# Attention-times-V regrouped: transposed probabilities gathered in shared tiles, wider PV matmuls per key block, zero-padded compressed V, and on-chip buffers re-budgeted

A Trainium2 kernel in Tile, reviewed for correctness before it was run.

## The reference

~~~python
import math
import jax, jax.numpy as jnp
from jax import lax
import numpy as np
D_MODEL = 1024
BATCH = 1
SEQ = 512
DEPTH = 1
HEAD_DIM = 64
D_MIX = D_MODEL
A_HEADS = D_MIX // 2 // HEAD_DIM
A_KV = A_HEADS // 4
B_HEADS = D_MIX // 2 // HEAD_DIM
B_KV = B_HEADS // 4
D_A = A_HEADS * HEAD_DIM
D_B = B_HEADS * HEAD_DIM
KV_A = A_KV * HEAD_DIM
KV_B = B_KV * HEAD_DIM
N_HEADS_TOTAL = A_HEADS + B_HEADS
SWA_WINDOW = 128
ATTN_BLOCK = 128
CMP_LEN = 32
CMP_STRIDE = 16
CMP_HIDDEN = 256
SEL_LEN = 64
SEL_TOPK = 16
NSA_WINDOW = 512
NSA_Q_CHUNK = 32
N_NSA_BRANCHES = 3
N_BUCKETS = 32
MAX_DISTANCE = 128
FORCE_BONUS = 1e4
EPS = 1e-6
PROJ_SIZES = (D_A, KV_A, KV_A, D_A,
              D_B, KV_B, KV_B, KV_B, KV_B, KV_B, KV_B, D_B, B_HEADS * N_NSA_BRANCHES)
D_PROJ = sum(PROJ_SIZES)
kernel_name = "hybrid_swa_sink_nsa_adaln_block"
def _split_points():
    pts, acc = [], 0
    for s in PROJ_SIZES[:-1]:
        acc += s
        pts.append(acc)
    return pts
def rms_norm(x, gain):
    xf = x.astype(jnp.float32)
    y = xf * lax.rsqrt(jnp.mean(xf * xf, -1, keepdims=True) + EPS)
    return (y * gain.astype(jnp.float32)).astype(x.dtype)
def qk_norm(t, gain):
    tf = t.astype(jnp.float32)
    return tf * lax.rsqrt(jnp.mean(tf * tf, -1, keepdims=True) + EPS) * gain.astype(jnp.float32)
def t5_bucket(dist):
    n = jnp.maximum(dist, 0)
    max_exact = N_BUCKETS // 2
    nf = jnp.maximum(n, 1).astype(jnp.float32)
    large = max_exact + (jnp.log(nf / max_exact) / math.log(MAX_DISTANCE / max_exact)
                         * (N_BUCKETS - max_exact)).astype(jnp.int32)
    large = jnp.minimum(large, N_BUCKETS - 1)
    return jnp.where(n < max_exact, n, large)
def masked_softmax(logits, mask, sink=None):
    z = jnp.where(mask, logits, -jnp.inf)
    m = jnp.max(z, -1, keepdims=True)
    if sink is not None:
        m = jnp.maximum(m, sink)
    m = jnp.where(jnp.isfinite(m), m, 0.0)
    e = jnp.where(mask, jnp.exp(z - m), 0.0)
    denom = jnp.sum(e, -1, keepdims=True)
    if sink is not None:
        denom = denom + jnp.exp(sink - m)
    return e / jnp.maximum(denom, 1e-30)
def banded_gqa(q, k, v, window, head_bias, sinks):
    Bn, S, H, D = q.shape
    G = k.shape[2]
    R = H // G
    nblk = S // ATTN_BLOCK
    span = window + ATTN_BLOCK
    kp = jnp.pad(k.astype(jnp.float32), ((0, 0), (window, 0), (0, 0), (0, 0)))
    vp = jnp.pad(v.astype(jnp.float32), ((0, 0), (window, 0), (0, 0), (0, 0)))
    qb = q.reshape(Bn, nblk, ATTN_BLOCK, G, R, D).transpose(1, 0, 2, 3, 4, 5)
    hb = head_bias.astype(jnp.float32)
    sink = None if sinks is None else sinks.astype(jnp.float32).reshape(G, R, 1, 1)
    q_off = jnp.arange(ATTN_BLOCK)
    k_off = jnp.arange(span)
    def block(args):
        qi, i = args
        start = i * ATTN_BLOCK
        kb = lax.dynamic_slice_in_dim(kp, start, span, axis=1)
        vb = lax.dynamic_slice_in_dim(vp, start, span, axis=1)
        t = start + q_off
        s = start - window + k_off
        dist = t[:, None] - s[None, :]
        mask = (dist >= 0) & (dist < window) & (s[None, :] >= 0)
        bias = hb[t5_bucket(dist)].reshape(ATTN_BLOCK, span, G, R).transpose(2, 3, 0, 1)
        logits = jnp.einsum('btgrd,bsgd->bgrts', qi, kb) + bias
        p = masked_softmax(logits, mask, sink)
        return jnp.einsum('bgrts,bsgd->btgrd', p, vb)
    out = lax.map(block, (qb, jnp.arange(nblk)))
    return out.transpose(1, 0, 2, 3, 4, 5).reshape(Bn, S, H, D)
def compress_blocks(t, pos, w1, w2):
    Bn, S, G, D = t.shape
    nc = (S - CMP_LEN) // CMP_STRIDE + 1
    idx = jnp.arange(nc)[:, None] * CMP_STRIDE + jnp.arange(CMP_LEN)[None, :]
    blocks = t[:, idx] + pos[None, None, :, None, :]
    flat = blocks.transpose(0, 1, 3, 2, 4).reshape(Bn, nc, G, CMP_LEN * D)
    return jax.nn.silu(flat @ w1) @ w2
def nsa_cmp_sel(q, k_cmp, v_cmp, k_sel, v_sel, head_bias):
    Bn, S, H, D = q.shape
    G = k_sel.shape[2]
    R = H // G
    nc = k_cmp.shape[1]
    ns = S // SEL_LEN
    topk = min(SEL_TOPK, ns)
    qc_len = NSA_Q_CHUNK
    nch = S // qc_len
    kc = k_cmp.astype(jnp.float32)
    vc = v_cmp.astype(jnp.float32)
    ks_b = k_sel.astype(jnp.float32).reshape(Bn, ns, SEL_LEN, G, D).transpose(0, 3, 1, 2, 4)
    vs_b = v_sel.astype(jnp.float32).reshape(Bn, ns, SEL_LEN, G, D).transpose(0, 3, 1, 2, 4)
    c_lo = jnp.arange(nc) * CMP_STRIDE
    c_end = c_lo + CMP_LEN - 1
    s_lo = jnp.arange(ns) * SEL_LEN
    overlap = jnp.clip(jnp.minimum(c_lo[:, None] + CMP_LEN, s_lo[None, :] + SEL_LEN)
                       - jnp.maximum(c_lo[:, None], s_lo[None, :]), 0, None).astype(jnp.float32) / CMP_LEN
    tbl = head_bias.astype(jnp.float32).reshape(N_BUCKETS, G, R).transpose(1, 0, 2)
    g_idx = jnp.arange(G)[None, :, None, None]
    blk = jnp.arange(ns)
    gather = jax.vmap(jax.vmap(lambda kb, ix: kb[ix]))
    qch = q.reshape(Bn, nch, qc_len, G, R, D).transpose(1, 0, 2, 3, 4, 5)
    def chunk(args):
        qi, i = args
        t = i * qc_len + jnp.arange(qc_len)
        logits_c = jnp.einsum('btgrd,bngd->bgrtn', qi, kc)
        p_c = masked_softmax(logits_c, c_end[None, :] <= t[:, None])
        o_cmp = jnp.einsum('bgrtn,bngd->btgrd', p_c, vc)
        imp = jnp.einsum('bgrtn,nj->bgtj', p_c, overlap)
        cur = t // SEL_LEN
        valid = blk[None, :] <= cur[:, None]
        forced = (blk[None, :] == 0) | (blk[None, :] == cur[:, None]) | (blk[None, :] == cur[:, None] - 1)
        score = jnp.where(valid, imp + jnp.where(forced, FORCE_BONUS, 0.0), -jnp.inf)
        _, sel = lax.top_k(score, topk)
        kg = gather(ks_b, sel).reshape(Bn, G, qc_len, topk * SEL_LEN, D)
        vg = gather(vs_b, sel).reshape(Bn, G, qc_len, topk * SEL_LEN, D)
        spos = (sel[..., None] * SEL_LEN + jnp.arange(SEL_LEN)).reshape(Bn, G, qc_len, topk * SEL_LEN)
        dist = t[None, None, :, None] - spos
        bias = tbl[g_idx, t5_bucket(dist)].transpose(0, 1, 4, 2, 3)
        logits_s = jnp.einsum('btgrd,bgtld->bgrtl', qi, kg) + bias
        p_s = masked_softmax(logits_s, (dist >= 0)[:, :, None])
        o_sel = jnp.einsum('bgrtl,bgtld->btgrd', p_s, vg)
        return o_cmp, o_sel
    o_cmp, o_sel = lax.map(chunk, (qch, jnp.arange(nch)))
    o_cmp = o_cmp.transpose(1, 0, 2, 3, 4, 5).reshape(Bn, S, H, D)
    o_sel = o_sel.transpose(1, 0, 2, 3, 4, 5).reshape(Bn, S, H, D)
    return o_cmp, o_sel
def hybrid_layer(x, c, w_ada, b_ada, norm_gain, w_in, b_nsa_gate, q_gain_a, k_gain_a, sinks,
                 q_gain_b, k_gain_cmp, k_gain_sel, k_gain_win, cmp_pos_k, cmp_pos_v,
                 w_cmp_k1, w_cmp_k2, w_cmp_v1, w_cmp_v2, w_out, rel_bias):
    Bn, S, _ = x.shape
    qscale = HEAD_DIM ** -0.5
    mod = jax.nn.silu(c) @ w_ada + b_ada
    shift, scale, gate = jnp.split(mod, 3, axis=-1)
    h = rms_norm(x, norm_gain) * (1 + scale[:, None, :]) + shift[:, None, :]
    proj = h @ w_in
    (q_a, k_a, v_a, z_a, q_b, kc, vc, ks, vs, kw, vw, z_b, g_b) = jnp.split(proj, _split_points(), axis=-1)
    heads = lambda t, n: t.reshape(Bn, S, n, HEAD_DIM)
    qa = qk_norm(heads(q_a, A_HEADS), q_gain_a) * qscale
    ka = qk_norm(heads(k_a, A_KV), k_gain_a)
    o_a = banded_gqa(qa, ka, heads(v_a, A_KV), SWA_WINDOW, rel_bias[:, :A_HEADS], sinks)
    bias_b = rel_bias[:, A_HEADS:]
    qb = qk_norm(heads(q_b, B_HEADS), q_gain_b) * qscale
    k_cmp = qk_norm(compress_blocks(heads(kc, B_KV), cmp_pos_k, w_cmp_k1, w_cmp_k2), k_gain_cmp)
    v_cmp = compress_blocks(heads(vc, B_KV), cmp_pos_v, w_cmp_v1, w_cmp_v2)
    k_sel = qk_norm(heads(ks, B_KV), k_gain_sel)
    k_win = qk_norm(heads(kw, B_KV), k_gain_win)
    o_cmp, o_sel = nsa_cmp_sel(qb, k_cmp, v_cmp, k_sel, heads(vs, B_KV), bias_b)
    o_win = banded_gqa(qb, k_win, heads(vw, B_KV), NSA_WINDOW, bias_b, None)
    gb = jax.nn.sigmoid((g_b + b_nsa_gate).astype(jnp.float32)).reshape(Bn, S, B_HEADS, N_NSA_BRANCHES, 1)
    o_b = gb[..., 0, :] * o_cmp + gb[..., 1, :] * o_sel + gb[..., 2, :] * o_win
    y = jnp.concatenate([o_a.reshape(Bn, S, D_A) * jax.nn.silu(z_a.astype(jnp.float32)),
                         o_b.reshape(Bn, S, D_B) * jax.nn.silu(z_b.astype(jnp.float32))], axis=-1)
    out = y.astype(x.dtype) @ w_out
    return x + gate[:, None, :] * out
def setup_inputs(seed: int = 0) -> dict:
    key = jax.random.key(seed)
    ks = jax.random.split(key, 24)
    nrm = lambda k, shape, s: jax.random.normal(k, shape, jnp.float32) * s
    gain = lambda k, shape: 1.0 + 0.1 * jax.random.normal(k, shape, jnp.float32)
    L = DEPTH
    return {
        "x": nrm(ks[0], (BATCH, SEQ, D_MODEL), 1.0),
        "c": nrm(ks[1], (BATCH, D_MODEL), 1.0),
        "w_ada": nrm(ks[2], (L, D_MODEL, 3 * D_MODEL), 0.5 * D_MODEL ** -0.5),
        "b_ada": nrm(ks[3], (L, 3 * D_MODEL), 0.01),
        "norm_gain": gain(ks[4], (L, D_MODEL)),
        "w_in": nrm(ks[5], (L, D_MODEL, D_PROJ), D_MODEL ** -0.5),
        "b_nsa_gate": nrm(ks[6], (L, B_HEADS * N_NSA_BRANCHES), 0.1),
        "q_gain_a": gain(ks[7], (L, HEAD_DIM)),
        "k_gain_a": gain(ks[8], (L, HEAD_DIM)),
        "sinks": nrm(ks[9], (L, A_HEADS), 1.0),
        "q_gain_b": gain(ks[10], (L, HEAD_DIM)),
        "k_gain_cmp": gain(ks[11], (L, HEAD_DIM)),
        "k_gain_sel": gain(ks[12], (L, HEAD_DIM)),
        "k_gain_win": gain(ks[13], (L, HEAD_DIM)),
        "cmp_pos_k": nrm(ks[14], (L, CMP_LEN, HEAD_DIM), 0.5),
        "cmp_pos_v": nrm(ks[15], (L, CMP_LEN, HEAD_DIM), 0.5),
        "w_cmp_k1": nrm(ks[16], (L, CMP_LEN * HEAD_DIM, CMP_HIDDEN), (CMP_LEN * HEAD_DIM) ** -0.5),
        "w_cmp_k2": nrm(ks[17], (L, CMP_HIDDEN, HEAD_DIM), CMP_HIDDEN ** -0.5),
        "w_cmp_v1": nrm(ks[18], (L, CMP_LEN * HEAD_DIM, CMP_HIDDEN), (CMP_LEN * HEAD_DIM) ** -0.5),
        "w_cmp_v2": nrm(ks[19], (L, CMP_HIDDEN, HEAD_DIM), CMP_HIDDEN ** -0.5),
        "w_out": nrm(ks[20], (L, D_MIX, D_MODEL), D_MIX ** -0.5),
        "rel_bias": nrm(ks[21], (N_BUCKETS, N_HEADS_TOTAL), 0.5),
    }
def reference(x, c, w_ada, b_ada, norm_gain, w_in, b_nsa_gate, q_gain_a, k_gain_a, sinks,
              q_gain_b, k_gain_cmp, k_gain_sel, k_gain_win, cmp_pos_k, cmp_pos_v,
              w_cmp_k1, w_cmp_k2, w_cmp_v1, w_cmp_v2, w_out, rel_bias):
    for l in range(DEPTH):
        x = hybrid_layer(x, c, w_ada[l], b_ada[l], norm_gain[l], w_in[l], b_nsa_gate[l],
                         q_gain_a[l], k_gain_a[l], sinks[l], q_gain_b[l], k_gain_cmp[l],
                         k_gain_sel[l], k_gain_win[l], cmp_pos_k[l], cmp_pos_v[l],
                         w_cmp_k1[l], w_cmp_k2[l], w_cmp_v1[l], w_cmp_v2[l], w_out[l], rel_bias)
    return x
_drawn_inputs = setup_inputs
def setup_inputs(seed=0):
    import zlib
    import numpy as np
    out = dict(_drawn_inputs(seed))
    spreads = {}
    factors = {'b_ada': 8.0,
     'norm_gain': 5.675,
     'b_nsa_gate': 8.0,
     'q_gain_a': 8.0,
     'k_gain_a': 8.0,
     'sinks': 40.15,
     'q_gain_b': 8.0,
     'k_gain_cmp': 8.0,
     'k_gain_sel': 8.0,
     'k_gain_win': 8.0,
     'cmp_pos_k': 8.0,
     'cmp_pos_v': 2.705,
     'w_cmp_k1': 5.355,
     'w_cmp_k2': 5.53,
     'rel_bias': 3.987}
    for name, (base, spread) in spreads.items():
        noise = np.random.default_rng([zlib.crc32(name.encode()), seed]).standard_normal(out[name].shape)
        drawn = base * np.exp(spread * noise) if base else spread * noise
        out[name] = __import__('jax').numpy.asarray(drawn.astype(out[name].dtype))
    for name, factor in factors.items():
        out[name] = (out[name] * factor).astype(out[name].dtype)
    return out
~~~

## The kernel before

This version passed the check below.

Parts that the change does not touch are left out, as marked.

~~~python
from contextlib import ExitStack, contextmanager
import numpy as np
import concourse.bass as bass
import concourse.tile as tile
from concourse import mybir
from concourse._compat import with_exitstack
F32 = mybir.dt.float32
F32R = mybir.dt.float32r
I32 = mybir.dt.int32
BF16 = mybir.dt.bfloat16
AF = mybir.ActivationFunctionType
OP = mybir.AluOpType
AX = mybir.AxisListType
PSUM = bass.MemoryType.PSUM
DRAM = bass.MemoryType.DRAM
S, D, HD, NB = 512, 1024, 64, 4
EPS = 1e-6
BIG = 1e30
MAGIC, NEWTON = 0x5F1FFFF9, (0.703952253, 2.38924456)
BUCKET_STARTS = [0, 1, 2, 3, 4, 5, 6, 7, 8, 9, 10, 11, 12, 13, 14, 15, 16, 19, 21, 24, 27, 31, 35, 40,
                 46, 52, 59, 67, 77, 87, 99, 113]
LINE = 640
GW = 280
AHEAD = 6
NT2 = 38
WAIT_L, WAIT_M = 4, (0, 8)
PER_A, PER_B = 3.6, (3.5, 1.6, 7)
ND = (11, 0, 1, 2)
NR = 4
LW = 4
PE_MOD = (0, 1)
GATE_WAIT = 8
def rev(ap):
    dims = [list(e) for e in ap.ap]
    step, n = dims[-1]
    dims[-1] = [-step, n]
    return bass.AP(tensor=ap.tensor, offset=ap.offset + step * (n - 1), ap=dims)
class Stream:
    def __init__(self, gen):
        self.gen, self.done, self.debt = gen, False, 0.0
    def adv(self, us):
        self.debt += us
        while not self.done and self.debt > 0:
            try:
                self.debt -= next(self.gen)
            except StopIteration:
                self.done = True
    def drain(self):
        self.adv(1e9)
@contextmanager
def in_order(tc, after=(), only=None):
    traced = tc.nc.cur_bb.bb.instructions
    n = len(traced)
    last = dict(after)
    yield last
    info = mybir.DependencyInfo(mybir.DependencyClass.NoSync, mybir.DependencyReason.DATA)
    for i in tc.nc.cur_bb.bb.instructions[n:]:
        if only and i.engine != only:
            continue
        if i.engine in last:
            tc.add_manual_dep(i, last[i.engine].name, info, reason="in_order")
        last[i.engine] = i
@with_exitstack
def hybrid_layer_kernel(ctx, tc, A, out):
    nc = tc.nc
    PE, DVE, ACT, POOL, SP = nc.tensor, nc.vector, nc.scalar, nc.gpsimd, nc.sync
    dram = ctx.enter_context(tc.tile_pool(name="dram", bufs=1, space=DRAM))
    con = ctx.enter_context(tc.tile_pool(name="con", bufs=1))
    t2 = ctx.enter_context(tc.tile_pool(name="t2", bufs=NT2))
    rawp = ctx.enter_context(tc.tile_pool(name="rawp", bufs=5))
    pw = ctx.enter_context(tc.tile_pool(name="pw", bufs=4))
    sm = ctx.enter_context(tc.tile_pool(name="sm", bufs=2))
    def T2(dt, name):
        return t2.tile([128, S], dt, name=name, tag="t2")
    def rsqrt(v, n):
        y = sm.tile([128, n], F32, name="n_y")
        t = sm.tile([128, n], F32, name="n_t")
# ... lines 78 to 80 left out
        DVE.scalar_tensor_tensor(y, t, 0.375 * NEWTON[0] * NEWTON[1], y, op0=OP.add, op1=OP.mult)
        DVE.tensor_tensor(t, y, y, op=OP.mult)
        DVE.scalar_tensor_tensor(t, t, 64.0 / 9.0, v, op0=OP.mult, op1=OP.mult)
        DVE.scalar_tensor_tensor(t, t, -10.0 / 3.0, t, op0=OP.add, op1=OP.mult)
        DVE.scalar_tensor_tensor(y, t, 5.0, y, op0=OP.add, op1=OP.mult)
        return y
    first = con.tile([128, 168], F32, name="first")
    cT, prm, ident = first[:, 0:8], first[:, 8:40], first[:, 40:168]
    rest = con.tile([128, 1216], F32, name="rest")
    sml, anti = rest[:, 0:416], rest[:, 416:544]
    pos = rest[:, 544:576].rearrange("p (a b) -> p a b", a=2)
    w2 = rest[:, 576:832].rearrange("p (a b d) -> p a b d", a=2, b=2)
    cmask = rest[:, 832:960].rearrange("p (a b) -> p a b", a=NB)
    qga, kga, qgb, kgs, kgw, kgc = (sml[:, 64 * i:64 * i + 64] for i in range(6))
    bnsa, sinks = sml[:, 384:408], sml[:, 408:416]
    ident_r = con.tile([128, 128], F32R, name="ident_r")
    ones = con.tile([128, 1], F32, name="ones")
    DVE.memset(ones, 1.0)
    hh = [T2(F32R, f"hh{k}") for k in range(8)]
    hl = [T2(F32R, f"hl{k}") for k in range(8)]
    scb = con.tile([128, D], F32, name="scb")
    gate = con.tile([128, 8], F32, name="gate")
    line_d = dram.tile([2, 8, LINE], F32, name="line_d")
    kg = rest[:, 960:1216].rearrange("p (a d) -> p a d", a=4)
    nsink = con.tile([128, 8], F32, name="nsink")
    sc_col = con.tile([128, 8], F32, name="sc_col")
    prm1 = con.tile([128, 8], F32, name="prm1")
    va = con.tile([128, NB, 128], F32, name="va")
    vs = con.tile([128, NB, 128], F32, name="vs")
    vw = con.tile([128, NB, 128], F32, name="vw")
    gsig = con.tile([128, NB, 24], F32, name="gsig")
    grev = con.tile([128, NB, 24], F32, name="grev")
    raw_order = [(g, h) for g in ("kv_cmp", "kv_sel", "kv_win_g") for h in range(2)]
    raw_order += [(f"cmp{kv}", q) for q in range(4) for kv in range(2)]
    raw_order += [(g, h) for g in ("q_b0", "q_b1", "z_a0", "z_a1", "z_b0", "z_b1", "gate0", "o0", "gate1", "o1",
                                   "gate2", "o2", "gate3", "o3") for h in range(2)]
    raws, pieces, pending = {}, {}, list(raw_order)
    def load_next():
        if pending:
            g, h = pending.pop(0)
            t = rawp.tile([128, 4, GW], F32, name="raw")
            if g[:4] == "gate":
                raws[g, h] = t.rearrange("p a b -> p (a b)")[:, 0:D]
                SP.dma_start(raws[g, h], A["w_gate"][2 * int(g[4]) + h])
                return
            n = A["w_" + g].shape[3]
            SP.dma_start(t[:, :, 0:n], A["w_" + g][h])
            raws[g, h] = t[:, :, 0:n]
    COL = ("kv_cmp", "z_a0", "z_a1", "z_b0", "z_b1", "o0", "o1", "o2", "o3")
# ... lines 130 to 133 left out
    def split(g, p):
        if g in COL:
            src = raws[g, p % 2][:, :, 128 * (p // 2):128 * (p // 2) + 128]
        else:
            src = raws[g, p // 2][:, 2 * (p % 2):2 * (p % 2) + 2, :]
        sh = [src.shape[1], src.shape[2]]
        view = lambda t: t[:, 0:sh[0] * sh[1]].rearrange("p (k n) -> p k n", k=sh[0])
        wh = view(pw.tile([128, 2 * GW], F32R, name="wh"))
        wl = view(pw.tile([128, 2 * GW], F32R, name="wl"))
        ACT.activation(wh, src, AF.Copy)
        DVE.tensor_tensor(wl, src, wh.bitcast(F32), op=OP.subtract)
        pieces[g, p] = (wh, wl)
        if p == 3 or (p == (2 if g in COL else 1)):
            load_next()
    def split_to(g, p, ahead):
        while split_done[0] < min(len(split_list), split_pos[g, p] + ahead + 1):
            n, q = split_list[split_done[0]]
            if not all((n, h) in raws for h in ((0, 1) if n in COL else (q // 2,))):
                break
            split(n, q)
            split_done[0] += 1
    st = ExitStack()
    stp = st.enter_context(tc.tile_pool(name="stp", bufs=1))
    ps_pj = ctx.enter_context(tc.tile_pool(name="ps_pj", bufs=2, space=PSUM))
    spb = st.enter_context(tc.tile_pool(name="spb", bufs=1, space=PSUM))
    xf = stp.tile([128, 168 + NB * D], F32, name="xf")
    xn = xf[:, 168:168 + NB * D].rearrange("p (t d) -> p t d", t=NB)
    xTp = stp.tile([128, 8, S], F32, name="xTp")
    xT = [xTp[:, k] for k in range(8)]
    ada, wst = {}, {}
    ada_ring = stp.tile([128, NR, 2, D], F32, name="ada_ring")
    wst_ring = stp.tile([128, NR, 768], F32, name="wst_ring")
# ... lines 166 to 172 left out
    scz = con.tile([128, 8, 32], F32, name="scz")
    macc, pcs = {}, {}
    AB = con.tile([128, 8, 2], F32, name="AB")
    modt = con.tile([128, 8], F32, name="modt")
    def mod_pe(k):
        pm = ps_pj.tile([128, 512], F32, name="pj")[:, 0:256]
        for e in range(2):
            for c in range(4):
                PE.matmul(pm[32 * c:32 * c + 32, :], scz[:, 4 * e + c, :], ada[k][:, e, 256 * c:256 * c + 256],
                          start=e == 0, stop=e == 1, skip_group_check=True)
            yield
        macc[k] = stp.tile([128, 2, 128], F32, name="macc", bufs=2)
        ACT.activation(macc[k].rearrange("p a b -> p (a b)"), pm, AF.Copy)
    def mod_col(k):
        pc = pcs[k] = ps_pj.tile([128, 512], F32, name="pj")
        for s in range(2):
            PE.matmul(pc[:, s:s + 1], macc[k][:, s, :], ones, start=True, stop=True)
    def mod_ab(k):
        pc = pcs.pop(k)
# ... lines 192 to 200 left out
    pj_q = [spb.tile([128, 512], F32, name=f"sq{tb}") for tb in range(4)]
    pj_kv = [spb.tile([128, 2, 256], F32, name=f"skv{p}") for p in range(2)]
    flat_kv = [t.rearrange("p a b -> p (a b)") for t in pj_kv]
    bl = rawp.tile([128, 4, GW], F32, name="raw").rearrange("p a b -> p (a b)")[:, 0:LINE + 32]
    lsb = con.tile([64, 320], F32, name="lsb")
# ... lines 206 to 210 left out
    def weights_high(k):
        ws[k] = (stp.tile([128, 768], F32R, name="swh", bufs=3), stp.tile([128, 768], F32R, name="swl", bufs=3))
        ACT.activation(ws[k][0], wst[k], AF.Copy)
    def weights_low(k):
        DVE.tensor_tensor(ws[k][1], wst[k], ws[k][0].bitcast(F32), op=OP.subtract)
    def scaled(k, by, parts=(slice(0, S),)):
        y[k] = xT[k]
        for c in parts:
            DVE.tensor_tensor(y[k][:, c], xT[k][:, c], by[:, c], op=OP.mult)
    def h_high(k, parts=(slice(0, S),)):
        hf[k] = T2(F32, "hf")
        for t in (hh[k], hf[k]):
# ... lines 223 to 236 left out
    with in_order(tc) as begun:
        zero = con.tile([128, 512], BF16, name="zero")
# ... lines 239 to 263 left out
        th = con.tile([128, 8], F32, name="th")
# ... lines 265 to 269 left out
        ss = con.tile([128, 8], F32, name="ss")
        sqs = stp.tile([128, D], F32, name="sqs")
        sqd = stp.tile([128, 512], F32, name="sqd")
# ... lines 273 to 285 left out
        sx = con.tile([128, NB], F32, name="sx")
# ... lines 287 to 304 left out
        rbp = ps_pj.tile([128, 512], F32, name="pj")
# ... lines 306 to 317 left out
        rb = stp.tile([128, S], F32, name="rb")
# ... lines 319 to 368 left out
    mp = ctx.enter_context(tc.tile_pool(name="mp", bufs=1))
    qraw = mp.tile([128, NB, 512], F32, name="qraw")
# ... lines 371 to 384 left out
    ps_px = ctx.enter_context(tc.tile_pool(name="ps_px", bufs=1, space=PSUM))
    ps_t = ctx.enter_context(tc.tile_pool(name="ps_t", bufs=2, space=PSUM))
    ps_s = ctx.enter_context(tc.tile_pool(name="ps_s", bufs=2, space=PSUM))
    ps_o = ctx.enter_context(tc.tile_pool(name="ps_o", bufs=1, space=PSUM))
    def W2(name, shape=(128, 512)):
        return mp.tile(list(shape), F32, name=name, tag="w2", bufs=5)
    def PT():
        return ps_t.tile([128, 512], F32, name="pt")
    n_pj = [0]
    def PJ():
        n_pj[0] += 1
        return (ps_px if n_pj[0] % 3 == 0 else ps_pj).tile([128, 512], F32, name="pj")
    def unit_nat(g, tbs, n, bank):
        cost = 3 * max(n, 256) * 0.000425
        for t, tb in enumerate(tbs):
            for k in range(8):
# ... lines 401 to 405 left out
                yield cost
    def unit_col(g, ch, bank, src=(hh, hl), cols=slice(0, S)):
        for k in range(8):
            split_to(g, 2 * ch + k // 4, AHEAD)
# ... lines 410 to 414 left out
    @contextmanager
    def block():
        with in_order(tc, chain, PE.engine) as last:
            yield
# ... lines 419 to 422 left out
    for g in range(2):
        kT[0, g] = mp.tile([128, 2, S], F32R, name=f"kT0{g}")
        kTb[g] = mp.tile([128, 2, 2, S], F32R, name=f"kTb{g}")
        for br in range(2):
            kT[1 + br, g] = kTb[g][:, br]
    def sumsq(dst, src, nblk, on_act):
        sq = W2("sq")[:, 0:nblk * HD]
        if on_act:
# ... lines 431 to 438 left out
    def q_scale(src, rn, heads):
# ... lines 440 to 442 left out
        qc = mp.tile([128, 8, 2, HD], F32R, name="qc", tag="qc", bufs=2)
# ... lines 444 to 446 left out
        for n, h in enumerate(heads):
# ... lines 448 to 454 left out
            if n:
                DVE.tensor_copy(dst, src_)
            else:
                ACT.activation(dst, src_, AF.Copy)
            yield 0.44
    def k_scale(ty, src, rn):
        kn = W2("kn", (128, 8, HD))
        DVE.tensor_tensor(kn, src.rearrange("p t (g d) -> p (t g) d", d=HD), rn[:, :, None].to_broadcast([128, 8, HD]),
                          op=OP.mult)
        DVE.tensor_tensor(kn, kn, kg[:, ty:ty + 1, :].to_broadcast([128, 8, HD]), op=OP.mult)
        kc = mp.tile([128, 2, 8, HD], F32R, name="kc", tag="qc", bufs=2)
        ACT.activation(kc[:, 0], kn, AF.Copy)
        DVE.tensor_tensor(kc[:, 1], kn, kc[:, 0].bitcast(F32), op=OP.subtract)
        yield 0.0
        for hl_ in range(2):
            pt = PT()
            for t in range(NB):
                PE.transpose(pt[:, t * 128:(t + 1) * 128].bitcast(F32R),
                             kc[:, hl_, 2 * t:2 * t + 2].rearrange("p g d -> p (g d)"), ident_r)
            for g in range(2):
                src_ = pt[64 * g:64 * g + 64, :]
                ACT.activation(kT[ty, g][0:64, hl_, :], src_, AF.Copy)
                DVE.tensor_copy(kT[ty, g][64:128, hl_, :], src_)
            yield 0.44
    rn_a = {}
    def prep_a():
        ss = sm.tile([128, 40], F32, name="ss_a")
        for tb in range(NB):
            DVE.tensor_reduce(ss[:, 8 * tb:8 * tb + 8], qsq[tb].rearrange("p (b d) -> p b d", d=HD), AX.X, OP.add)
        DVE.tensor_reduce(ss[:, 32:40], ksq.rearrange("p t (g d) -> p (t g) d", d=HD), AX.X, OP.add)
        rn = rn_a[0] = rnorm(ss, 40)
        yield 0.0
        yield from k_scale(0, kraw, rn[:, 32:40])
        yield from prep_q_a(0)
    def prep_q_a(r):
        pair = lambda ap: ap.rearrange("p (t g r) -> p t g r", t=NB, g=2)[:, :, :, r]
        q4 = qraw.rearrange("p t (g r d) -> p t g r d", g=2, r=4)
        yield from q_scale(q4[:, :, :, r], pair(rn_a[0][:, 0:32]), (r, 4 + r))
    X, vc, PTc = {}, {}, {}
    def cmp_x(kv, bank):
        tt = T2(F32, "cmpt").rearrange("p (g n i) -> p g n i", g=2, i=8)
        for g in range(2):
            for par in range(2):
                src = bank[64 * g:64 * g + 64, par:512:2].rearrange("p (n i) -> p n i", i=8)
                dst = tt[64 * par:64 * par + 64, g]
                if g:
                    DVE.tensor_copy(dst, src)
                else:
                    ACT.activation(dst, src, AF.Copy)
        x = mp.tile([128, 2, 2, 32, 8], F32, name="pp", bufs=3)
        with in_order(tc, begun):
            DVE.memset(x[:, 1, :, 31:32], 0.0)
        for half, n in ((0, 32), (1, 31)):
            DVE.tensor_tensor(x[:, half, :, 0:n], tt[:, :, 32 - n:32],
                              pos[:, kv, None, None, 8 * half:8 * half + 8].to_broadcast([128, 2, n, 8]), op=OP.add)
        X[kv] = x
    def cmp_mlp():
        ph = ps_s.tile([128, 512], F32, name="s")
        for half in range(2):
            for _ in range(WAIT_M[half]):
                yield 0.0
            with block():
                for ii in range(8 * half, 8 * half + 8):
                    for kv in range(2):
                        PE.matmul(ph[64 * kv:64 * kv + 64, 0:256], X[kv][:, half, :, :, ii % 8].rearrange("p g n -> p (g n)"),
                                  raws[f"cmp{kv}", ii // 4][:, ii % 4, :], start=ii == 0, stop=ii == 15,
                                  skip_group_check=True)
                    if ii % 4 == 3:
                        load_next()
# ... lines 524 to 529 left out
        yield 0.0
        pt = PT()
        for hc in range(2):
            PE.transpose(pt[:, 128 * hc:128 * hc + 128], sh[:, 128 * hc:128 * hc + 128], ident)
        sT = W2("csT", (128, 2, 64))
        sTv = W2("csTv", (128, 2, 2, 4, 32))
        ptv = pt[:, 0:256].rearrange("p (c n) -> p c n", c=2)
        ACT.activation(sT, ptv[:, :, 0:64], AF.Copy, scale=0.5)
        for hc in range(2):
            DVE.tensor_scalar(sTv[:, hc], ptv[:, hc, 64:128].rearrange("p (g n) -> p g n", g=2)[:, :, None, :]
                              .to_broadcast([128, 2, 4, 32]), 0.5, None, op0=OP.mult)
        yield 0.25
        po = ps_s.tile([128, 512], F32, name="s")
        for hc in range(2):
            PE.matmul(po[0:64, 0:64], sT[:, hc, :], w2[:, 0, hc, :], start=hc == 0, stop=hc == 1)
        pv = ps_s.tile([128, 512], F32, name="s")
        for g in range(2):
            for hc in range(2):
                PE.matmul(pv[:, 64 * g:64 * g + 64], sTv[:, hc, g].rearrange("p r n -> p (r n)"), w2[:, 1, hc, :],
                          start=hc == 0, stop=hc == 1)
        for g in range(2):
            vc[g] = mp.tile([128, HD], F32, name=f"vc{g}")
            ACT.activation(vc[g], pv[:, 64 * g:64 * g + 64], AF.Copy)
        kcn = mp.tile([64, 2, HD], F32, name="kcn")
        sq = mp.tile([64, HD], F32, name="kcsq")
        ssk = sm.tile([128, 1], F32, name="ssk")
        DVE.memset(ssk, 1.0)
        ACT.activation(sq, po[0:64, 0:64], AF.Square, accum_out=ssk[0:64, :])
        rn = rnorm(ssk, 1)
        DVE.scalar_tensor_tensor(kcn, po[0:64, None, 0:64].to_broadcast([64, 2, HD]), rn[0:64, :],
                                 kg[0:64, 3:4, :].to_broadcast([64, 2, HD]), op0=OP.mult, op1=OP.mult)
        yield 1.3
        pt = PT()
        PE.transpose(pt[:, 0:64], kcn.rearrange("p a d -> p (a d)"), ident[0:64, 0:64])
        kTc = mp.tile([128, 2, 32], F32, name="kTc")
        DVE.tensor_copy(kTc.rearrange("p g n -> p (g n)"), pt[:, 0:64])
        yield 0.1
        X["kTc"] = kTc
    def cmp_attn():
        kTc = X["kTc"]
        L = [mp.tile([128, 2, 257], F32, name="pa", bufs=3).rearrange("p a b -> p (a b)")[:, 0:512]
             .rearrange("p (a b c) -> p a b c", a=2, b=2) for _ in range(2)]
        pss = [ps_s.tile([128, 512], F32, name="s"), PJ()]
        with block():
            for g in range(2):
                for r in range(4):
                    PE.matmul(pss[g][32 * r:32 * r + 32, :], kTc[:, g, :], qs[8 + 4 * g + r].bitcast(F32),
                              start=True, stop=True)
        for g in range(2):
            ps = pss[g]
            st_ = W2("cst")
            ACT.activation(st_.rearrange("p (i q) -> p i q", i=NB), rev(ps.rearrange("p (i q) -> p i q", i=NB)), AF.Copy)
            yield 0.95
            pt = PT()
            for i in range(NB):
                PE.transpose(pt[:, 128 * i:128 * i + 128], st_[:, 128 * i:128 * i + 128], ident)
            for i in range(NB):
                DVE.tensor_tensor(L[i // 2][:, i % 2, g].rearrange("p (r n) -> p r n", r=4),
                                  pt[:, 128 * i:128 * i + 128].rearrange("p (r n) -> p r n", r=4),
                                  cmask[:, i:i + 1, :].to_broadcast([128, 4, 32]), op=OP.add)
            yield 0.44
        for e in range(2):
            Lv = L[e].rearrange("p i g (r n) -> p (i g r) n", n=32)
            m = sm.tile([128, 16], F32, name="cm")
            DVE.tensor_reduce(m, Lv, AX.X, OP.max)
            DVE.tensor_scalar(m, m, -1e25, None, op0=OP.max)
            DVE.tensor_tensor(Lv, Lv, m[:, :, None].to_broadcast([128, 16, 32]), op=OP.subtract)
            ACT.activation(Lv, Lv, AF.Exp)
            dn = sm.tile([128, 16], F32, name="cd")
            DVE.tensor_reduce(dn, Lv, AX.X, OP.add)
            DVE.tensor_scalar(dn, dn, 1e-30, None, op0=OP.max)
            DVE.reciprocal(dn, dn)
            DVE.tensor_tensor(dn.rearrange("p (i h) -> p i h", i=2), dn.rearrange("p (i h) -> p i h", i=2),
                              gsig[:, 2 * e:2 * e + 2].rearrange("p i (h c) -> p i h c", c=3)[:, :, :, 0], op=OP.mult)
            DVE.tensor_tensor(Lv, Lv, dn[:, :, None].to_broadcast([128, 16, 32]), op=OP.mult)
            yield 0.0
        for _ in range(WAIT_L):
            yield 0.0
        for g in range(2):
            pt = PT()
            for i in range(NB):
                PE.transpose(pt[:, 128 * i:128 * i + 128], L[i // 2][:, i % 2, g, :], ident)
            PTc[g] = T2(F32, f"ptc{g}")
            ACT.activation(PTc[g], pt, AF.Copy)
            yield 0.44
    gates, seen, step = list(range(8)), {}, [0]
    def gate_row(wait=GATE_WAIT):
        step[0] += 1
        if not gates:
            return
        n = gates[0]
        key = (f"gate{n // 2}", n % 2)
        if key in raws and step[0] >= seen.setdefault(n, step[0]) + wait:
            gates.pop(0)
            row_sum(raws[key], prm[:, 16 + n:17 + n], gate[:, n:n + 1])
            load_next()
    posts = []
    def with_posts(gen, gate_too=False):
        for cost in gen:
            if posts:
                c = next(posts[0], None)
                if c is None:
                    posts.pop(0)
                else:
                    cost += c
            if gate_too:
# ... lines 636 to 640 left out
    def post_k(ty, kr):
        ss = sm.tile([128, 8], F32, name="ss_k")
        sumsq(ss, kr.rearrange("p t n -> p (t n)"), 8, True)
        rn = rnorm(ss, 8)
        yield from k_scale(ty, kr, rn)
# ... lines 646 to 653 left out
    def post_q(qr, half):
        ss = sm.tile([128, 16], F32, name="ss_q")
# ... lines 656 to 663 left out
    def gen1():
# ... lines 665 to 686 left out
        for half in range(2):
            qr = mp.tile([128, NB, 256], F32, name="pp", bufs=3)
# ... lines 689 to 712 left out
    def gen2():
        posts.append(cmp_attn())
        for n in range(8):
            b = PJ()
# ... lines 717 to 720 left out
    def load_bias_a(r):
        t = mp.tile([128, 2, 256], F32, name="bias", bufs=4)
        for g in range(2):
            src = line_d[0, 4 * g + r:4 * g + r + 1, :]
            SP.dma_start(t[:, g, :], bass.AP(tensor=src.tensor, offset=src.offset + 256, ap=[[1, 128], [1, 256]]))
        bias["a", r] = t
    def load_bias_b(r):
        for g in range(2):
            t = mp.tile([128, 512], F32, name="bias", bufs=4)
            src = line_d[1, 4 * g + r:4 * g + r + 1, :]
            SP.dma_start(t, bass.AP(tensor=src.tensor, offset=src.offset, ap=[[1, 128], [1, 512]]))
            bias["b", r, g] = t
    def slot_scores_both(sl, P):
        r = sl["id"][1]
        nm = sm.tile([128, 2, 2], F32, name="nm2", bufs=2)
        dn = sm.tile([128, 2, 2], F32, name="dn2", bufs=2)
        for g in range(2):
            ps = ps_s.tile([128, 512], F32, name="s")[:, 0:256].rearrange("p (b k) -> p b k", b=2)
            for hl_ in range(2):
                PE.matmul(ps, qs[8 + 4 * g + r][:, 0:128], kTb[g][:, :, hl_, 0:128], start=hl_ == 0, stop=hl_ == 1)
            for b in range(2):
                DVE.tensor_tensor_reduce(out=P[:, g, 128 * b:128 * b + 128], in0=ps[:, b], in1=bias["b", r, g][:, 384:512],
                                         scale=1.0, scalar=3e38, op0=OP.add, op1=OP.min, accum_out=nm[:, g, b:b + 1])
        for g in range(2):
            for b in range(2):
                v = P[:, g, 128 * b:128 * b + 128]
                ACT.activation(v, v, AF.Exp, bias=nm[:, g, b:b + 1], scale=-1.0, accum_out=dn[:, g, b:b + 1])
        sl.update(P=P, dn=dn, w=256, lo=0)
    def slot_scores(sl):
        kind, r, br, i = sl["id"]
        lo = max(0, i - 1) * 128 if kind == "a" else 0
        w = (i + 1) * 128 - lo
        P = mp.tile([128, 2, 257], F32, name="pa", bufs=3) if kind == "a" else mp.tile([128, 2, 512], F32, name="pp", bufs=3)
        if br == 3:
            slot_scores_both(sl, P)
            return
        nm = sm.tile([128, 2], F32, name="nm", bufs=4)
        dn = sm.tile([128, 2], F32, name="dn", bufs=4)
        ps_a = ps_s.tile([128, 512], F32, name="s") if kind == "a" else None
        for g in range(2):
            h = (0 if kind == "a" else 8) + 4 * g + r
            n = max(w, 256)
            ps = ps_a[:, 256 * g:256 * g + n] if kind == "a" else ps_s.tile([128, 512], F32, name="s")[:, 0:n]
            k = kT[br, g]
            for hl_ in range(2):
                PE.matmul(ps, qs[h][:, 128 * i:128 * i + 128], k[:, hl_, lo:lo + n], start=hl_ == 0, stop=hl_ == 1)
            if kind == "a":
                bt, init = bias["a", r][:, g, 256 - w:256], nsink[:, h:h + 1]
            else:
                bt, init = bias["b", r, g][:, 512 - w:512], 3e38
            DVE.tensor_tensor_reduce(out=P[:, g, 0:w], in0=ps[:, 0:w], in1=bt, scale=1.0, scalar=init,
                                     op0=OP.add, op1=OP.min, accum_out=nm[:, g:g + 1])
        e = w
        if kind == "a":
            POOL.tensor_copy(P[:, :, w:w + 1], nsink[:, r:8:4][:, :, None])
            e = w + 1
        for g in range(2):
            ACT.activation(P[:, g, 0:e], P[:, g, 0:e], AF.Exp, bias=nm[:, g:g + 1], scale=-1.0,
                           accum_out=dn[:, g:g + 1])
        sl.update(P=P, dn=dn, w=w, lo=lo)
    def slot_scale(sl):
        kind, r, br, i = sl["id"]
        P, dn, w = sl["P"], sl["dn"], sl["w"]
        gates = grev.rearrange("p i (g r c) -> p i g r c", g=2, c=3)[:, i, :, r]
        if br == 3:
            rr = sm.tile([128, 2, 2], F32, name="rr2", bufs=2)
            DVE.reciprocal(rr, dn)
            for g in range(2):
                for b in range(2):
                    v = P[:, g, 128 * b:128 * b + 128]
                    DVE.tensor_scalar(v, v, rr[:, g, b:b + 1], gates[:, g, 1 + b:2 + b], op0=OP.mult, op1=OP.mult)
            return
        rr = sm.tile([128, 2], F32, name="rr", bufs=4)
        DVE.reciprocal(rr, dn)
        for g in range(2):
            v = P[:, g, 0:w]
            if kind == "b":
                DVE.tensor_scalar(v, v, rr[:, g:g + 1], gates[:, g, br:br + 1], op0=OP.mult, op1=OP.mult)
            elif g:
                ACT.activation(v, v, AF.Copy, scale=rr[:, g:g + 1])
            else:
                DVE.tensor_scalar(v, v, rr[:, g:g + 1], None, op0=OP.mult)
    def slot_trans(sl):
        kind, r, br, i = sl["id"]
        P, w = sl["P"], sl["w"]
        nb = w // 128
        if nb <= 2:
            T = T2(F32, "ptT").rearrange("p (g b q) -> p g b q", g=2, b=2)
            pt = PT()
            for g in range(2):
                for b in range(nb):
                    PE.transpose(pt[:, (nb * g + b) * 128:(nb * g + b + 1) * 128], P[:, g, b * 128:(b + 1) * 128], ident)
            ACT.copy(T[:, :, 0:nb, :], rev(pt[:, 0:2 * nb * 128].rearrange("p (g b q) -> p g b q", g=2, b=nb)))
            sl["T"] = [T[:, g] for g in range(2)]
        else:
            sl["T"] = []
            for g in range(2):
                T = T2(F32, "ptT").rearrange("p (b q) -> p b q", b=4)
                sl["T"].append(T)
                pt = PT()
                for b in range(nb):
                    PE.transpose(pt[:, b * 128:(b + 1) * 128], P[:, g, b * 128:(b + 1) * 128], ident)
                ACT.copy(T[:, 0:nb, :], rev(pt[:, 0:nb * 128].rearrange("p (b q) -> p b q", b=nb)))
    po = {}
    def slot_pv(sl):
        kind, r, br, i = sl["id"]
        if (kind, r) not in po:
            po[kind, r] = ps_o.tile([128, 512], F32, name="po")
        o = po[kind, r]
        v = (va, vs, vw, None)[br]
        nb, j0 = sl["w"] // 128, sl["lo"] // 128
        last = kind == "a"
        first_of = kind == "a" or br == 3
        for b in range(nb):
            for g in range(2):
                vb = (vs, vw)[b][:, 0] if br == 3 else v[:, j0 + b]
                PE.matmul(o[64 * g:64 * g + 64, 128 * i:128 * i + 128], vb[:, 64 * g:64 * g + 64],
                          sl["T"][g][:, b, :], start=first_of and b == 0, stop=last and b == nb - 1,
                          skip_group_check=True)
        if i == NB - 1 and br in (0, 2):
            if kind == "b":
                for g in range(2):
                    PE.matmul(o[64 * g:64 * g + 64, :], vc[g][32 * r:32 * r + 32, :],
                              PTc[g][32 * r:32 * r + 32, :], start=False, stop=True, skip_group_check=True)
            if kind == "a":
                o_a[r] = T2(F32, f"oa{r}")
                ACT.activation(o_a[r], o, AF.Copy)
            elif r in sz:
                make_y(4 + r, o, sz[r])
            else:
                o_a["b", r] = T2(F32, f"ob{r}")
                ACT.activation(o_a["b", r], o, AF.Copy)
    def run(slots, stream):
        n = len(slots)
        group = []
        for t in range(n + 3):
            per = PER_A if t < 16 else PER_B[t - 16 >= PER_B[2]]
            if t < n:
                kind, r, br, i = slots[t]["id"]
                if kind == "a" and i == 0 and r >= 2:
                    load_bias_b(r - 2)
            if 0 <= t - 2 < n:
                with block():
                    slot_trans(slots[t - 2])
            if 0 <= t - 1 < n:
                slot_scale(slots[t - 1])
            if t < n:
                with block():
                    slot_scores(slots[t])
            stream.adv(per / 2)
            if 0 <= t - 3 < n:
                group.append(slots[t - 3])
                kind, r, br, i = slots[t - 3]["id"]
                if i == NB - 1:
                    with block():
                        for sl in group:
                            slot_pv(sl)
                    group = []
                    if kind == "b" and br == 2 and r + 2 < 4:
                        load_bias_b(r + 2)
            stream.adv(per / 2)
    for r in range(4):
        load_bias_a(r)
    def gen12():
        yield from gen1()
        yield from gen2()
    stream = Stream(gen12())
    pa = prep_a()
    for cost in pa:
        stream.adv(max(cost, 0.5))
    for r in range(3, 0, -1):
        posts.insert(0, prep_q_a(r))
    run([{"id": ("a", r, 0, i)} for r in range(4) for i in range(NB)]
        + [{"id": ("b", r, *bi)} for r in range(4) for bi in [(3, 0)] + [(br, i) for br in (1, 2) for i in range(1, NB)]],
        stream)
    stream.drain()
    for r in range(4):
        if 4 + r not in yh:
            make_y(4 + r, o_a["b", r], sz[r])
    for n in range(8):
        xr = mp.tile([128, S], F32, name="xr", tag="qc", bufs=2)
        SP.dma_start(xr, A["xT"][n])
        f = W2("fin")
        for c in halves if n == 7 else (slice(0, S),):
            b = PJ()[:, 0:c.stop - c.start]
            for _ in unit_col(f"o{n // 2}", n % 2, b, (yh, yl), c):
                gate_row()
            while gates and gates[0] <= n:
                gate_row(0)
            DVE.scalar_tensor_tensor(f[:, c], b, gate[:, n:n + 1], xr[:, c], op0=OP.mult, op1=OP.add)
            SP.dma_start(out[n][:, c], f[:, c])
def _layout(inp):
# ... lines 913 to 919 left out
    a["w_ada_ss"] = cc(np.stack([wa[:, :, 0:2, k].transpose(1, 0, 2, 3).reshape(128, 2, D) if k in PE_MOD
                                 else rows[0:2, k].transpose(1, 0, 2) for k in range(8)]))
    a["w_gate"] = rows[2]
    halves = lambda t: cc(t.reshape(t.shape[0], 2, 4, t.shape[2]).transpose(1, 0, 2, 3))
# ... lines 924 to 948 left out
    w2 = np.stack([g("w_cmp_k2")[0].reshape(2, 128, 64), g("w_cmp_v2")[0].reshape(2, 128, 64)]).transpose(2, 0, 1, 3)
    t = np.arange(S).reshape(NB, 128).T[:, :, None]
    cmask = np.where(16 * np.arange(32)[None, None, :] + 31 <= t, 0.0, -BIG).astype(np.float32)
    a["rest"] = cc(np.concatenate([np.broadcast_to(smalls, (128, 416)), eye[::-1], pos.reshape(128, -1),
                                   w2.reshape(128, -1), cmask.reshape(128, -1)], axis=1))
# ... lines 954 to 962 left out
    a["bias"] = cc(np.concatenate([oh, rb], axis=1))
    return a
def kernel(**inputs):
    import concourse.bacc as bacc
    from concourse.bass_utils import run_bass_kernel_spmd
    nc = bacc.Bacc("TRN2", target_bir_lowering=False, num_devices=1)
    arrays, aps = {}, {}
    for name, arr in _layout(inputs).items():
        arrays[f"in_{name}"] = arr
        aps[name] = nc.dram_tensor(f"in_{name}", arr.shape, mybir.dt.from_np(arr.dtype), kind="ExternalInput").ap()
    out = nc.dram_tensor("out_dram", (8, 128, S), F32, kind="ExternalOutput").ap()
    with tile.TileContext(nc, auto_bufs=True) as tc:
        hybrid_layer_kernel(tc, aps, out)
    r = run_bass_kernel_spmd(nc, [arrays], core_ids=[0])
    return np.ascontiguousarray(r.results[0]["out_dram"].reshape(D, S).T).reshape(1, S, D)
~~~

## The change

The PV step is issued once per branch and key block, so one load of V serves up to 384 query columns instead of 128. The transposed probabilities of a group are collected in persistent tiles `TT0`, `TT1` and `TTb`, laid out so that the queries of one key block are contiguous. The compressed branch uses a full 128-row contraction, with each head's `vc` rows kept and the others zeroed. `hh` and `hl` move to the constant pool and the shared 2 KiB ring shrinks by the same 16 slots.

~~~diff
--- before.py
+++ after.py
@@ -21,9 +21,9 @@
                  46, 52, 59, 67, 77, 87, 99, 113]
 LINE = 640
 GW = 280
 AHEAD = 6
-NT2 = 38
+NT2 = 22
 WAIT_L, WAIT_M = 4, (0, 8)
 PER_A, PER_B = 3.6, (3.5, 1.6, 7)
 ND = (11, 0, 1, 2)
 NR = 4
@@ -95,10 +95,10 @@
     bnsa, sinks = sml[:, 384:408], sml[:, 408:416]
     ident_r = con.tile([128, 128], F32R, name="ident_r")
     ones = con.tile([128, 1], F32, name="ones")
     DVE.memset(ones, 1.0)
-    hh = [T2(F32R, f"hh{k}") for k in range(8)]
-    hl = [T2(F32R, f"hl{k}") for k in range(8)]
+    hhl = [con.tile([128, 8, S], F32R, name=name) for name in ("hh", "hl")]
+    hh, hl = ([t[:, k] for k in range(8)] for t in hhl)
     scb = con.tile([128, D], F32, name="scb")
     gate = con.tile([128, 8], F32, name="gate")
     line_d = dram.tile([2, 8, LINE], F32, name="line_d")
     kg = rest[:, 960:1216].rearrange("p (a d) -> p a d", a=4)
@@ -547,10 +547,13 @@
             for hc in range(2):
                 PE.matmul(pv[:, 64 * g:64 * g + 64], sTv[:, hc, g].rearrange("p r n -> p (r n)"), w2[:, 1, hc, :],
                           start=hc == 0, stop=hc == 1)
         for g in range(2):
-            vc[g] = mp.tile([128, HD], F32, name=f"vc{g}")
-            ACT.activation(vc[g], pv[:, 64 * g:64 * g + 64], AF.Copy)
+            vc[g] = mp.tile([128, 4, HD], F32, name=f"vc{g}")
+            POOL.memset(vc[g], 0.0)
+            for r in range(4):
+                own = slice(32 * r, 32 * r + 32)
+                ACT.activation(vc[g][own, r, :], pv[own, 64 * g:64 * g + 64], AF.Copy)
         kcn = mp.tile([64, 2, HD], F32, name="kcn")
         sq = mp.tile([64, HD], F32, name="kcsq")
         ssk = sm.tile([128, 1], F32, name="ssk")
         DVE.memset(ssk, 1.0)
@@ -803,46 +806,58 @@
     def slot_trans(sl):
         kind, r, br, i = sl["id"]
         P, w = sl["P"], sl["w"]
         nb = w // 128
+        if br == 3:
+            T = zeroth[r] = T2(F32, "ptT").rearrange("p (g b q) -> p g b q", g=2, b=2)
+        elif kind == "a":
+            T = turned(kind, r, br)[:, :, i + sl["lo"] // 128:][:, :, 0:nb]
+        else:
+            T = turned(kind, r, br)[:, :, 0:nb, 128 * i - 128:128 * i]
         if nb <= 2:
-            T = T2(F32, "ptT").rearrange("p (g b q) -> p g b q", g=2, b=2)
             pt = PT()
             for g in range(2):
                 for b in range(nb):
                     PE.transpose(pt[:, (nb * g + b) * 128:(nb * g + b + 1) * 128], P[:, g, b * 128:(b + 1) * 128], ident)
-            ACT.copy(T[:, :, 0:nb, :], rev(pt[:, 0:2 * nb * 128].rearrange("p (g b q) -> p g b q", g=2, b=nb)))
-            sl["T"] = [T[:, g] for g in range(2)]
+            ACT.copy(T, rev(pt[:, 0:2 * nb * 128].rearrange("p (g b q) -> p g b q", g=2, b=nb)))
         else:
-            sl["T"] = []
             for g in range(2):
-                T = T2(F32, "ptT").rearrange("p (b q) -> p b q", b=4)
-                sl["T"].append(T)
                 pt = PT()
                 for b in range(nb):
                     PE.transpose(pt[:, b * 128:(b + 1) * 128], P[:, g, b * 128:(b + 1) * 128], ident)
-                ACT.copy(T[:, 0:nb, :], rev(pt[:, 0:nb * 128].rearrange("p (b q) -> p b q", b=nb)))
+                ACT.copy(T[:, g], rev(pt[:, 0:nb * 128].rearrange("p (b q) -> p b q", b=nb)))
+    TT, zeroth = {}, {}
+    def turned(kind, r, br):
+        key = "b" if kind == "b" else r % 2
+        if key not in TT:
+            TT[key] = mp.tile([128, 2, NB, 384] if kind == "b" else [128, 2, 7, 128], F32, name=f"TT{key}")
+        return TT[key]
     po = {}
-    def slot_pv(sl):
-        kind, r, br, i = sl["id"]
+    def group_pv(kind, r, br):
         if (kind, r) not in po:
             po[kind, r] = ps_o.tile([128, 512], F32, name="po")
         o = po[kind, r]
-        v = (va, vs, vw, None)[br]
-        nb, j0 = sl["w"] // 128, sl["lo"] // 128
-        last = kind == "a"
-        first_of = kind == "a" or br == 3
-        for b in range(nb):
+        v = (va, vs, vw)[br]
+        T = turned(kind, r, br)
+        todo = []
+        if kind == "a":
+            for j in (0, 2, 1, 3):
+                nq = min(2, NB - j)
+                todo.append((j, 128 * j, 128 * nq, [T[:, g, 2 * j:2 * j + nq] for g in range(2)], j % 2 == 0, j % 2 == 1))
+        else:
+            todo.append((0, 0, 128, [zeroth[r][:, g, br - 1] for g in range(2)], br == 1, False))
+            for j in range(NB):
+                q0 = max(128, 128 * j)
+                todo.append((j, q0, S - q0, [T[:, g, j, q0 - 128:384] for g in range(2)], br == 1 and j == 0, False))
+        for j, q0, n, src, begin, end in todo:
             for g in range(2):
-                vb = (vs, vw)[b][:, 0] if br == 3 else v[:, j0 + b]
-                PE.matmul(o[64 * g:64 * g + 64, 128 * i:128 * i + 128], vb[:, 64 * g:64 * g + 64],
-                          sl["T"][g][:, b, :], start=first_of and b == 0, stop=last and b == nb - 1,
+                PE.matmul(o[64 * g:64 * g + 64, q0:q0 + n], v[:, j, 64 * g:64 * g + 64], src[g], start=begin, stop=end,
                           skip_group_check=True)
-        if i == NB - 1 and br in (0, 2):
+        if br in (0, 2):
             if kind == "b":
                 for g in range(2):
-                    PE.matmul(o[64 * g:64 * g + 64, :], vc[g][32 * r:32 * r + 32, :],
-                              PTc[g][32 * r:32 * r + 32, :], start=False, stop=True, skip_group_check=True)
+                    PE.matmul(o[64 * g:64 * g + 64, :], vc[g][:, r, :], PTc[g], start=False, stop=True,
+                              skip_group_check=True)
             if kind == "a":
                 o_a[r] = T2(F32, f"oa{r}")
                 ACT.activation(o_a[r], o, AF.Copy)
             elif r in sz:
@@ -851,35 +866,30 @@
                 o_a["b", r] = T2(F32, f"ob{r}")
                 ACT.activation(o_a["b", r], o, AF.Copy)
     def run(slots, stream):
         n = len(slots)
-        group = []
         for t in range(n + 3):
             per = PER_A if t < 16 else PER_B[t - 16 >= PER_B[2]]
             if t < n:
                 kind, r, br, i = slots[t]["id"]
                 if kind == "a" and i == 0 and r >= 2:
                     load_bias_b(r - 2)
+            if 0 <= t - 3 < n:
+                kind, r, br, i = slots[t - 3]["id"]
+                if i == NB - 1:
+                    with block():
+                        group_pv(kind, r, br)
+                    if kind == "b" and br == 2 and r + 2 < 4:
+                        load_bias_b(r + 2)
             if 0 <= t - 2 < n:
                 with block():
                     slot_trans(slots[t - 2])
             if 0 <= t - 1 < n:
                 slot_scale(slots[t - 1])
             if t < n:
                 with block():
                     slot_scores(slots[t])
-            stream.adv(per / 2)
-            if 0 <= t - 3 < n:
-                group.append(slots[t - 3])
-                kind, r, br, i = slots[t - 3]["id"]
-                if i == NB - 1:
-                    with block():
-                        for sl in group:
-                            slot_pv(sl)
-                    group = []
-                    if kind == "b" and br == 2 and r + 2 < 4:
-                        load_bias_b(r + 2)
-            stream.adv(per / 2)
+            stream.adv(per)
     for r in range(4):
         load_bias_a(r)
     def gen12():
         yield from gen1()
~~~

## The check

The check is the build for the chip, then a run in the instruction-level simulator with its race detector on. The run must end, and the outputs must be finite and agree with the reference within bounds. The ways it can end:

A. it passes
B. a data race: two accesses to the same memory (SBUF, PSUM or DRAM) that nothing orders, a PSUM bank conflict among them
C. a semaphore race: a wait that different increments can meet, or an increment or clear that is not ordered with a wait and can change what the wait sees
D. deadlock or hang: instructions wait on each other for ever, whether the build finds the cycle, the simulator stops, or the run times out
E. NaN or inf turns up in an output or on the way
F. wrong values: finite, but they differ from the reference by more than the check allows
G. a read of memory that was never written or still holds another tile's data, or an access out of bounds
H. the build refuses the kernel: no space, an operand or instruction that the hardware rules do not allow, or a check of the builder such as low-precision accumulation
I. the chip stops the program with an error

## The review, before the run

**PSUM written-bits in `group_pv` (least trust).** All matmuls of one `(kind, r)` write one bank, `po`, at partitions `64*g:64*g+64`. According to the Trainium skill (PSUM — Partial Sum Buffer), a starting matmul clears the bits of the whole 2 KiB bank on the quadrants it writes. A later non-starting matmul then overwrites wherever a bit is clear.

The old kernel depended on exactly this. For kind "b", `first_of = kind == "a" or br == 3` started only on columns 0:128. Branch 1 then wrote 128:512 with no start, in a bank that the previous head had filled. Since that version passed, the simulator very likely models the bank-wide clear.

Kind "a" now runs `for j in (0, 2, 1, 3)` with start at `j % 2 == 0`:
- j=0 starts on 0:256 and sets those bits.
- j=2 starts on 256:512 and clears the bits of 0:256 on the same quadrants.
- j=1 writes 128:384 without a start. Columns 256:384 add correctly, but 128:256 have clear bits and are overwritten.
- j=3 adds to 384:512 correctly.

Queries 128..255 therefore lose all of key block 0, for all eight A heads.

Kind "b" has a second case:
- In branch 1 the zeroth entry starts on 0:128 (`br == 1`).
- The j=0 entry then starts on 128:512 (`br == 1 and j == 0`), clearing the bits of 0:128.
- Branch 2 writes 0:128 without a start, so the window term replaces the selection term for queries 0..127. The compressed term then adds normally.

Both results are finite. The old order, start at `b == 0` followed at once by its accumulation, never left a partial sum open across another start.

**Layout of the turned tiles: safe.** For "a" the index is `i + lo//128`, giving (0,0)=0, (1,0)=1, (1,1)=2 … (3,3)=6. Key block j therefore owns 2j and 2j+1, as read. For "b", block j is written for i ≥ max(1, j), and the read `q0 - 128:384` covers exactly those columns.

**Reuse of `TTb`: safe.** `group_pv` for slot t-3 is now emitted before `slot_trans(slots[t - 2])`. The overwrite therefore follows the reads in program order and Tile orders the two. `TT0` and `TT1` alternate by head. `zeroth[r]` is a fresh T2 tile that lives through both branch groups.

**Compressed V: safe.** `POOL.memset(vc[g], 0.0)` precedes four 32-row writes. The other heads' rows contribute zero times a finite `PTc`. Masked rows give zero probabilities, because the maximum is clamped at -1e25.

**T2 ring: tight but plausible.** Late live tiles are about 8 for A's y pairs, 2 per B head (8), `ptc` 2, early `sz` 2 and `zeroth` 1–2, so about 21–22 of 22. A stalled `sz` waits on the current head's queries, whose `zeroth` is already placed, so no cycle is visible. The bodies of `make_y` and the z units are not shown.

**Space.** T2 gives up 32 KiB and `con` takes 32 KiB. `TT0`, `TT1` and `TTb` add 7+7+12 KiB and `vc` adds 1.5 KiB. Plain sums of the declared buffers already exceeded SBUF in the passing version, so `auto_bufs` must pack them in a way these lines do not show. A refusal is possible.

**Shapes.** The "a" moving operand is `[128, nq, 128]` against a flat output of equal size. This is a small builder risk.

**Trace order.** `PTc` is needed 0.8 µs of stream time earlier than before, which is a minor risk.

**Races and semaphores.** No manual semaphores are touched. PE order is kept by `block()`, and PSUM evacuation is tracked by Tile.

Chances: A 11%, B 1%, C 1%, D 6%, E 2%, F 65%, G 3%, H 10%, I 1%.

Forecast: F

## The result

The version gave wrong values.

~~~text
output 0 (1, 512, 1024): relative error 3.273e-01 (under 2e-2 is asked for); farthest at (0, 5, 436): 17.439294815063477 for -29.12013816833496
~~~

## The repair

A later version passed the same check. Against the failing version:

~~~diff
--- before.py
+++ after.py
@@ -834,26 +834,26 @@
     po = {}
     def group_pv(kind, r, br):
         if (kind, r) not in po:
             po[kind, r] = ps_o.tile([128, 512], F32, name="po")
         o = po[kind, r]
         v = (va, vs, vw)[br]
         T = turned(kind, r, br)
         todo = []
         if kind == "a":
-            for j in (0, 2, 1, 3):
+            for j in range(NB):
                 nq = min(2, NB - j)
-                todo.append((j, 128 * j, 128 * nq, [T[:, g, 2 * j:2 * j + nq] for g in range(2)], j % 2 == 0, j % 2 == 1))
+                todo.append((j, 128 * j, 128 * nq, [T[:, g, 2 * j:2 * j + nq] for g in range(2)], j == 0, j == NB - 1))
         else:
             todo.append((0, 0, 128, [zeroth[r][:, g, br - 1] for g in range(2)], br == 1, False))
             for j in range(NB):
                 q0 = max(128, 128 * j)
-                todo.append((j, q0, S - q0, [T[:, g, j, q0 - 128:384] for g in range(2)], br == 1 and j == 0, False))
+                todo.append((j, q0, S - q0, [T[:, g, j, q0 - 128:384] for g in range(2)], False, False))
         for j, q0, n, src, begin, end in todo:
             for g in range(2):
                 PE.matmul(o[64 * g:64 * g + 64, q0:q0 + n], v[:, j, 64 * g:64 * g + 64], src[g], start=begin, stop=end,
                           skip_group_check=True)
         if br in (0, 2):
             if kind == "b":
                 for g in range(2):
                     PE.matmul(o[64 * g:64 * g + 64, :], vc[g][:, r, :], PTc[g], start=False, stop=True,
                               skip_group_check=True)
~~~

## Which parts matter

Each of these was run through the same check:

- only the part of the repair at lines 843 to 845 (from `for j in (0, 2, 1, 3):`) of the failing version: gave wrong values, as before
- only the part of the repair at lines 850 to 850 (from `todo.append((j, q0, S - q0, [T[:, g, j, q0 - 128:384] for g in range(2`) of the failing version: gave wrong values ("output 0 (1, 512, 1024): relative error 2.448e-01 (under 2e-2 is asked for); farthest at (0, 159, 844): -5.816201210021973 for 40.053348541259766")

## Why

**The fault.** In `group_pv`, every matmul of one `(kind, r)` accumulates into a single PSUM bank, `o = po[kind, r]`, on partitions `64 * g:64 * g + 64`. The new code issues a second start on the same quadrants of that bank while an earlier partial sum there still has additions to come. The Trainium skill (PSUM — Partial Sum Buffer) says that a starting matmul clears the written-bits of the whole bank on the quadrants it touches, and leaves the data. The next non-starting matmul then overwrites wherever the bit is clear.

**Kind "a".** The order is `for j in (0, 2, 1, 3)`, with start given by `j % 2 == 0`. The following happens for each `g`:

- j=0 starts and writes columns 0:256.
- j=2 starts and writes 256:512. The bits of 0:256 are now clear.
- j=1 writes 128:384 without a start. Columns 256:384 add, but 128:256 are overwritten.
- j=3 adds to 384:512.

Queries 128..255 lose the contribution of key block 0 in all eight A heads.

**Kind "b".** In branch 1 the `zeroth` entry starts on 0:128 because `br == 1`. The j=0 entry then starts on 128:512 because `br == 1 and j == 0`, which clears the bits of 0:128. In branch 2 the `zeroth` entry writes 0:128 without a start and replaces the selection term with the window term. The compressed matmul then adds normally. Queries 0..127 lose the selection branch in all eight B heads.

**The message.** The farthest point of the failing run, `(0, 5, 436)`, is token 5, inside the range that kind "b" damages. With only line 850 repaired, the farthest point is `(0, 159, 844)`. Token 159 lies in 128..255, the range that kind "a" damages, and the error falls from 3.273e-01 to 2.448e-01. All values stay finite, and `skip_group_check=True` skips the group check.

**The repair.** Both parts are needed: each alone still gave wrong values.

- Lines 843 to 845 leave one start for each `g`, that is for each pair of quadrants in the bank, at j=0 on 0:256. Then j=1 adds to 128:256 and overwrites 256:384, whose bits are clear. Next, j=2 adds to 256:384 and overwrites 384:512, and j=3 adds to 384:512.
- Line 850 makes the start of the j=0 entry `False`. The `zeroth` start of branch 1 has already cleared the bank, so j=0 simply overwrites 128:512. The bits of 0:128 survive until branch 2, which adds.

This is a cure: each column now receives one overwrite and then only additions.

Within lines 843 to 845, the start flag does the work. By the same rule, the old order `(0, 2, 1, 3)` with start only at `j == 0` would also be correct (not run). The change of the stop flag to `j == NB - 1` should not matter by the skill's account of that flag (not run separately).

The other edits of the failing version are unchanged in the repaired one, which passes. These are `NT2 = 22`, the `hhl` tiles, the padded `vc`, the `turned` layout and the new place of PV in `run`. None of them causes the failure.

**Not settled.** No error figure is printed for the run with only lines 843 to 845 repaired, so the size of the "b" fault alone is not shown.

## On a chip

Yes. The Trainium skill (PSUM — Partial Sum Buffer) reports the bank-wide clearing as measured on trn2, with wrong sums and no error raised. A chip would therefore drop the same partial sums silently.

## The review in hindsight

The review was right in letter and cause. The deciding step was to write out each matmul's column range beside its start flag: "Columns 256:384 add correctly, but 128:256 have clear bits and are overwritten". It did the same for kind "b", where the loss appears only in branch 2.

It also used the passing version as evidence that the simulator clears the whole bank. There, columns 128:512 of kind "b" were written with no start in a reused bank.

Both predicted query ranges match the farthest points of the two printed errors, tokens 5 and 159. The space, ring and shape doubts it left open were closed by the repaired version, which keeps those buffers and operand shapes and passes.

## What to carry to other kernels

When matmuls into one PSUM bank are reordered or widened, list each one's column range, quadrants and start flag in issue order. A start clears the written-bits of the whole bank on its quadrants, so any other columns there that still await additions will be overwritten. If several column ranges share a bank and quadrants and their sums are open at the same time, put the start only on the first matmul issued on those quadrants of the bank, and check that it covers each quadrant the later matmuls write (here each `g` needs its own start). In a bank that takes only matmuls, all with `skip_group_check=True` as here, a later matmul without a start overwrites in the columns that no matmul on those quadrants has written since that start, and adds in the others. Follow the partial sums across separate calls too, since here one was lost only when the next branch wrote.
